# One decoder layer: RWKV, sliding-window attention, memory cross-attention and feed-forward

A Trainium2 kernel in Tile, and a series of changes to it. Each change is traced through the code, then its result is given.

The kernel normalizes 1024 prompt tokens and 8 sample tokens, transposes them through PSUM, and splits them into high and low F32R parts. `in_proj` then forms each projection from three matmuls per 128-row slice. The RWKV branch runs as eight `unit` generators, each covering two head pairs (`e`) over 256 tokens in 64-token chunks, with the running state held in `states` and two attention branches and a feed-forward block around it. Before the feed-forward block, PSUM is divided into tags `mm`, `sm` and `cp` with 3, 3 and 2 slots, while SBUF tiles come from pools whose tags share slots. Tile derives the waits between PE, the Vector, Scalar and GpSimd engines and the DMA queues from the tiles that each instruction reads and writes.

## The inputs

The reference program's inputs, by name, type and shape:

~~~text
x_prompt: float32 [1, 1024, 1024]
x_sample: float32 [8, 1, 1024]
state_rwkv: float32 [1, 8, 8, 64, 64]
state_rwkv_shift: float32 [1, 8, 1792]
cache_swa_k: float32 [1, 8, 128, 2, 64]
cache_swa_v: float32 [1, 8, 128, 2, 64]
cache_mem_k: float32 [1, 8, 256, 4, 128]
cache_mem_v: float32 [1, 8, 256, 4, 128]
mem_prompt: float32 [1, 256, 1024]
norm_mix: float32 [1, 1024]
w_in: float32 [1, 1024, 6144]
rw_mu: float32 [1, 1792]
rw_w0: float32 [1, 512]
rw_w2: float32 [1, 64, 512]
rw_a0: float32 [1, 512]
rw_a2: float32 [1, 64, 512]
rw_g2: float32 [1, 128, 512]
rw_k_k: float32 [1, 512]
rw_k_a: float32 [1, 512]
rw_r_k: float32 [1, 8, 64]
rw_ln_w: float32 [1, 512]
rw_ln_b: float32 [1, 512]
q_norm: float32 [1, 64]
k_norm: float32 [1, 64]
swa_sinks: float32 [1, 8]
mem_norm: float32 [1, 1024]
w_mem_kv: float32 [1, 1024, 1024]
xq_norm: float32 [1, 128]
xk_norm: float32 [1, 128]
w_br_a: float32 [1, 512, 1024]
w_br_b: float32 [1, 512, 1024]
w_br_c: float32 [1, 512, 1024]
w_out: float32 [1, 1024, 1024]
norm_ffn: float32 [1, 1024]
w_up: float32 [1, 1024, 4096]
w_down: float32 [1, 4096, 1024]
~~~

## The kernel

This version passes the check below. Parts that the changes do not touch are left out, as marked.

~~~python
from contextlib import ExitStack
import numpy as np
import concourse.bass as bass
import concourse.tile as tile
from concourse import mybir
from concourse._compat import with_exitstack
F32 = mybir.dt.float32
F32R = mybir.dt.float32r
I32 = mybir.dt.int32
AF = mybir.ActivationFunctionType
ALU = mybir.AluOpType
AX = mybir.AxisListType
PSUM = bass.MemoryType.PSUM
DRAM = bass.MemoryType.DRAM
P = 128
T = 1024
NS = 8
NT = T + NS
D = 1024
KT = D // P
GR = [(0, 384), (384, 384), (768, 264)]
TT = [(i * P, P) for i in range(8)] + [(T, NS)]
RWC = 1792
NRT = RWC // P
Q0, K0, V0, X0, G0 = 1792, 2304, 2432, 2560, 3072
CH = 64
NC_ = T // CH
NEG = -1.0e30
HALF_E = 0.3032653298563167
MAGIC = float(0x5F3759DF)
HQ = NT // 4
CHAIN = {1: 0, 6: 0, 7: 0, 4: 0, 5: 1, 3: 1, 2: 2}
# ... lines 33 to 69 left out
def segments(c0, n):
    out = []
    for g, (s, w) in enumerate(GR):
        a, b = max(c0, s), min(c0 + n, s + w)
        if a < b:
            out.append((g, a - s, a - c0, b - a))
    return out
@with_exitstack
def tile_step(ctx, tc, I, O):
    nc = tc.nc
    V, A, G, PE, SY = nc.vector, nc.scalar, nc.gpsimd, nc.tensor, nc.sync
    cnt = [0]
    def mk(pool, tag, shape, dt=F32, bufs=1):
        cnt[0] += 1
        return pool.tile(list(shape), dt, name=f"{tag}_{cnt[0]}", tag=tag, bufs=bufs)
    cp = ctx.enter_context(tc.tile_pool(name="cp", bufs=1, reuse_waits="tile"))
    ring = ctx.enter_context(tc.tile_pool(name="ring", bufs=1, reuse_waits="tile"))
    hp_, pm_ = ExitStack(), ExitStack()
    hp = hp_.enter_context(tc.tile_pool(name="h", bufs=1, side="right", reuse_waits="tile"))
    pm = pm_.enter_context(tc.tile_pool(name="pm", bufs=1, space=PSUM))
    dr = ctx.enter_context(tc.tile_pool(name="dr", bufs=1, space=DRAM))
    def mm_bank(shape=(P, 512)):
        return mk(pm, "mm", shape, bufs=3)
    def sm_bank(shape=(P, 512)):
        return mk(pm, "sm", shape, bufs=3)
    def cp_bank(shape=(P, 512)):
        return mk(pm, "cp", shape, bufs=2)
    def copy(eng, out, in_):
        if eng is A:
            A.activation(out, in_, AF.Copy)
        else:
            eng.tensor_copy(out, in_)
    def rsqrt(v, y, t):
        V.tensor_scalar(y.bitcast(I32), v.bitcast(I32), 1, None, op0=ALU.logical_shift_right)
        V.tensor_scalar(y.bitcast(I32), y.bitcast(I32), -1.0, MAGIC, op0=ALU.mult, op1=ALU.add)
        for _ in range(3):
            V.tensor_tensor(t, y, y, ALU.mult)
            V.scalar_tensor_tensor(t, t, -0.5, v, ALU.mult, ALU.mult)
            V.scalar_tensor_tensor(y, t, 1.5, y, ALU.add, ALU.mult)
    def const(name, shape):
        t = mk(cp, name, shape)
        SY.dma_start(t, I[name])
        return t
# ... lines 113 to 116 left out
    def columns(rows):
        n = sum(r[1] for r in rows)
        vrow = mk(cp, f"vrow{n}", [n, P])
        at = 0
        for src, m, half in rows:
            if half:
                A.dma_start(vrow[at:at + m, 0:64], src)
                A.dma_start(vrow[at:at + m, 64:128], src)
            else:
                A.dma_start(vrow[at:at + m], src)
            at += m
# ... lines 128 to 133 left out
    def wload(src, a, n):
        st = mk(ring, "wst", [P, a, n], F32, 2)
        SY.dma_start(st, src)
        return st
    def wpiece(src, a, n, pool=None, tag="w", hbufs=2, eng=V, st=None):
        st = wload(src, a, n) if st is None else st
        hi = mk(pool or ring, tag + "h", [P, a, n], F32R, hbufs)
        lo = mk(pool or ring, tag + "l", [P, a, n], F32R, hbufs)
        with ExitStack() as held:
            for op in (hold.pop(0) if hold else ()):
                held.enter_context(tc.issue_after(op.ins))
            A.activation(hi, st, AF.Copy)
            last_lo[:] = [eng.tensor_tensor(lo, st, hi.bitcast(F32), ALU.subtract)]
        return hi, lo
    def dense(out, ws, xs, first=True, last=True):
        n = len(ws)
        for k in range(n):
            (wh, wl), (xh, xl) = ws[k], xs[k]
            PE.matmul(out, lhsT=wh, rhs=xh, start=first and k == 0, stop=False)
            PE.matmul(out, lhsT=wh, rhs=xl, start=False, stop=False)
            end = PE.matmul(out, lhsT=wl, rhs=xh, start=False, stop=last and k == n - 1)
        return end
    w_in = I["w_in"][0].rearrange("(k p) n -> p k n", p=P)
    h = [(mk(hp, f"hh{g}", [P, KT, w], F32R), mk(hp, f"hl{g}", [P, KT, w], F32R)) for g, (s, w) in enumerate(GR)]
    xT_d = mk(dr, "xT", [KT, P, NT])
    start = ExitStack()
    sp = start.enter_context(tc.tile_pool(name="start", bufs=1, reuse_waits="tile"))
    def norm_tile(pool, xt, rows, gain, on_act, put, bufs=3, fast=False):
        ss = mk(pool, "nss", [P, 3], F32, 3)
        sq, hn = mk(pool, "hsq", [P, D]), mk(pool, "hn", [P, D], F32, bufs)
        A.activation(sq[:rows], xt[:rows], AF.Square, accum_out=ss[:rows, 0:1])
        V.tensor_scalar(ss[:rows, 0:1], ss[:rows, 0:1], 1.0 / D, 1e-5, op0=ALU.mult, op1=ALU.add)
        rsqrt(ss[:rows, 0:1], ss[:rows, 1:2], ss[:rows, 2:3])
        (V if fast else G).tensor_tensor(hn[:rows], xt[:rows], gain[:rows], ALU.mult)
        if on_act:
            A.activation(hn[:rows], hn[:rows], AF.Copy, scale=ss[:rows, 1:2])
        else:
            V.tensor_scalar(hn[:rows], hn[:rows], ss[:rows, 1:2], None, op0=ALU.mult)
        for q in range(2):
            b = (sm_bank, cp_bank)[q]([P, 4, P])
            for k in range(4):
                PE.transpose(b[:, k, :rows], hn[:rows, (4 * q + k) * P:(4 * q + k + 1) * P], ident[:rows, :rows])
            put(b, q)
    def put_x(c0, n):
        def put(b, q):
            for g, off, boff, w in segments(c0, n):
                o = (slice(None), slice(4 * q, 4 * q + 4), slice(off, off + w))
                last[:] = (A.activation(h[g][0][o], b[:, :, boff:boff + w], AF.Copy),
                           V.tensor_tensor(h[g][1][o], b[:, :, boff:boff + w], h[g][0][o].bitcast(F32), ALU.subtract))
        return put
    xts, raw = [], []
    for i, (c0, n) in enumerate(TT):
        xt = mk(sp, "xin", [P, D], F32, 9)
        SY.dma_start(xt[:n], I["x_prompt"][0, c0:c0 + n, :] if c0 < T else I["x_sample"].rearrange("b s d -> (b s) d"))
        xts.append(xt)
        if i == 0:
# ... lines 190 to 194 left out
    last, pre = [], {}
    for i, (c0, n) in enumerate(TT):
        norm_tile(sp, xts[i], n, gmix, i in (1, 4, 7), put_x(c0, n), fast=i in (0, 1, 2))
        if i in (2, 5):
            c = 12 + len(pre)
            pre[c * P] = wpiece(None, KT, P, eng=(V, G)[1], st=raw[len(pre)])
    rows = [(I[n][0].rearrange("(a p) -> a p", p=P), m, False) for n, m in (
        ("rw_mu", 14), ("rw_w0", 4), ("rw_a0", 4), ("rw_k_k", 4), ("rw_k_a", 4))]
    rows.append((I["rw_r_k"][0].rearrange("(a h) d -> a (h d)", h=2), 4, False))
    rows += [(I[n][0].rearrange("(a p) -> a p", p=P), m, False) for n, m in (
        ("rw_ln_w", 4), ("rw_ln_b", 4), ("norm_ffn", 8))]
    rows += [(I["q_norm"], 1, True), (I["k_norm"], 1, True), (I["xq_norm"], 1, False)]
    pv = columns(rows)
    def col(c):
        return pv[:, c:c + 1]
    hsel = const("c_hsel", [P, 2])
    evs = [None, None]
    def in_proj(c0, evac):
        if not hold and evs[0] is not None:
            hold.append((evs[0],))
        w = pre.pop(c0, None) or wpiece(w_in[:, :, c0:c0 + P], KT, P, eng=G)
        for g, (s, n) in enumerate(GR):
            b = mm_bank([P, n])
            dense(b, [(w[0][:, k], w[1][:, k]) for k in range(KT)], [(h[g][0][:, k], h[g][1][:, k]) for k in range(KT)])
            op = evac(g, s, n, b)
        evs[:] = evs[1], op
    for (c0, n), xt in zip(TT, xts):
        xr = mk(sp, "xr", [P, KT, P], F32, 9)
        for q in range(2):
            b = (sm_bank, cp_bank)[q]([P, 4, P])
            for k in range(4):
                PE.transpose(b[:, k, :n], xt[:n, (4 * q + k) * P:(4 * q + k + 1) * P], ident[:n, :n])
# ... lines 227 to 231 left out
    def gates(n):
        for _ in range(min(n, len(todo))):
            i = todo.pop(0)
            def evac(g, s, w, b):
                gt = mk(hp, "gt", [P, w], F32, 2)
                op = A.activation(gt, b, AF.Tanh, scale=0.5)
                SY.dma_start(gate_d[i, :, s:s + w], gt)
                return op
            in_proj(G0 + i * P, evac)
# ... lines 241 to 248 left out
    ra = rwa.enter_context(tc.tile_pool(name="rwkva", bufs=1, reuse_waits="tile"))
    rk = rw.enter_context(tc.tile_pool(name="rwkvk", bufs=1, side="right", reuse_waits="tile"))
    zl = mk(rk, "zl", [P, 9, NRT])
    shT = mk(ra, "shT", [P, NS, NRT])
    shr = mk(ra, "shr", [NS * NRT, P])
    SY.dma_start(shr, I["state_rwkv_shift"][0].rearrange("b (t p) -> (b t) p", p=P))
    b = sm_bank([P, NS, NRT])
    PE.transpose(b.rearrange("p a b -> p (a b)"), shr, ident[:NS * NRT, :NS * NRT])
    V.tensor_copy(shT, b)
    gmask = mk(rk, "gmask", [P, P])
    SY.dma_start(gmask, I["c_gmask"])
    xinit = mk(ra, "xinit", [P, 8, 32])
    SY.dma_start(xinit, I["c_xinit"])
    wr = mk(ra, "CK", [P, 2, 512])
    for i, nm in enumerate(("rw_w2", "rw_a2")):
        for o in (0, 64):
            SY.dma_start(wr[o:o + 64, i], I[nm][0])
    wh, wl = mk(ra, "lwh", [P, 2, 512], F32R), mk(ra, "lwl", [P, 2, 512], F32R)
    A.activation(wh, wr, AF.Copy)
    for i in range(2):
        hs, ls = slice(i * 64, i * 64 + 64), slice(64 - i * 64, 128 - i * 64)
        V.tensor_tensor(wl[hs, i], wr[hs, i], wh[hs, i].bitcast(F32), ALU.subtract)
        V.memset(wl[ls, i].bitcast(F32), 0.0)
    g2 = mk(rk, "g2", [P, 512])
    SY.dma_start(g2, I["rw_g2"][0])
    hw0 = mk(rk, "hw0", [P, 12])
    V.tensor_scalar(hw0[:, 0:8], pv[:, C_W0:C_W0 + 8], 0.5, None, op0=ALU.mult)
    V.tensor_scalar(hw0[:, 8:12], pv[:, C_KA:C_KA + 4], -1.0, 1.0, op0=ALU.mult, op1=ALU.add)
    bvs = mk(cp, "bvs", [P, 4, NS])
    gs = mk(cp, "gs", [P, 4, NS])
    states = [[mk(rk, f"st{j}{i}", [P, P]) for i in range(2)] for j in range(4)]
    for j in range(4):
        for i in range(2):
            G.memset(states[j][i], 0.0)
    def rw_proj(mt, out):
        z = mk(ra, "z", [P, NT + 1])
        G.memset(z[:, 0:1], 0.0)
        def evac(g, s, n, b):
            return A.activation(z[:, 1 + s:1 + s + n], b, AF.Copy)
        in_proj(mt * P, evac)
        G.tensor_copy(zl[:, :, mt], z[:, T:T + 9])
        V.tensor_tensor(out[:, 0:T], z[:, 0:T], z[:, 1:T + 1], ALU.subtract)
        V.tensor_tensor(out[:, T:NT], shT[:, :, mt], z[:, T + 1:NT + 1], ALU.subtract)
        V.scalar_tensor_tensor(out, out, col(C_MU + mt), z[:, 1:NT + 1], ALU.mult, ALU.add)
    wd = mk(ra, "AT", [P, NT])
    rw_proj(12, wd)
    A.activation(wd[0:64], wd[0:64], AF.Tanh)
    wx = [mk(ra, f"lx{i}", [P, NT], F32R) for i in range(2)]
    for i in range(2):
        hs, ls = slice(i * 64, i * 64 + 64), slice(64 - i * 64, 128 - i * 64)
        A.activation(wx[i][hs], wd[hs], AF.Copy)
        V.tensor_tensor(wx[i][ls], wd[hs], wx[i][hs].bitcast(F32), ALU.subtract)
    sg = mk(rk, "sg", [P, NT])
    rw_proj(13, sg)
    A.activation(sg, sg, AF.Tanh, scale=0.5)
    V.tensor_scalar(sg, sg, 0.5, 0.5, op0=ALU.mult, op1=ALU.add)
    def pair_proj(j):
        for mt in (4 + j, j, 8 + j):
            zs = mk(ra, "zso", [P, NT])
            rw_proj(mt, zs)
            SY.dma_start(zs_d[mt], zs)
    pair_proj(0)
    mem_ = ExitStack()
    sp = mem_.enter_context(tc.tile_pool(name="mem", bufs=1, side="right", reuse_waits="tile"))
    def put_mem(t):
        def put(b, q):
            o = (slice(None), slice(4 * q, 4 * q + 4), slice(t * P, t * P + P))
            A.activation(hm[0][o], b, AF.Copy)
            V.tensor_tensor(hm[1][o], b, hm[0][o].bitcast(F32), ALU.subtract)
        return put
# ... lines 319 to 330 left out
    for hf in range(2):
# ... lines 332 to 338 left out
        for mt in range(2):
            if hf == 0:
# ... lines 341 to 351 left out
                G.dma_start(mk_d[mt], mkn)
            else:
                mvt = mk(sp, "mvt", [P, 512], F32, 2)
                A.activation(mvt, bb[mt], AF.Copy)
# ... lines 356 to 359 left out
    rp = rw.enter_context(tc.tile_pool(name="rwkvb", bufs=1, side="right", reuse_waits="tile"))
    W, Q4, HN = T // 2, T // 4, NC_ // 2
    WS = W + 2 * NS
    def unit(jj, q):
        u = 4 * jj + q
        t0 = Q4 * q
        end = q == 3
        n = WS if end else W
        tag = f'{jj}{q}'
        pr = slice(2 * jj, 2 * jj + 2)
        js = [slice((2 * jj + e) * P, (2 * jj + e + 1) * P) for e in range(2)]
        spans = [[slice(e * Q4, e * Q4 + Q4)] + ([slice(W + e * NS, W + e * NS + NS)] if end else []) for e in range(2)]
        banks = [(0, W, [(e, slice(e * Q4, e * Q4 + Q4), slice(t0, t0 + Q4)) for e in range(2)])]
        if end:
            banks.append((W, 2 * NS, [(e, slice(e * NS, e * NS + NS), slice(T, NT)) for e in range(2)]))
        zr, zk, zv = [mk(ra, nm, [P, WS]) for nm in ("zr", "zk", "zv")]
        for t, mt in ((zk, 4), (zr, 0), (zv, 8)):
            z = zs_d[mt + 2 * jj:mt + 2 * jj + 2].rearrange("j p n -> p j n")
            SY.dma_start(t[:, 0:W].rearrange("p (j n) -> p j n", j=2), z[:, :, t0:t0 + Q4])
            if end:
                SY.dma_start(t[:, W:n].rearrange("p (j n) -> p j n", j=2), z[:, :, T:NT])
        lw, aa = mk(ra, "lw", [P, WS]), mk(ra, "aa", [P, WS])
        for s, w, cols in banks:
            for x, t in enumerate((lw, aa)):
                b = sm_bank([P, w])
                for e, c, ts in cols:
                    PE.matmul(b[:, c], lhsT=wh[:, x, js[e]], rhs=wx[x][:, ts], start=True, stop=False)
                    PE.matmul(b[:, c], lhsT=wl[:, x, js[e]], rhs=wx[x][:, ts], start=False, stop=True)
                for e, c, ts in cols:
                    i = 4 * x + 2 * jj + e
                    A.activation(t[:, s + c.start:s + c.stop], b[:, c], AF.Tanh, bias=hw0[:, i:i + 1], scale=0.5)
        V.tensor_scalar(lw[:, :n], lw[:, :n], -HALF_E, -HALF_E, op0=ALU.mult, op1=ALU.add)
        V.tensor_scalar(aa[:, :n], aa[:, :n], 0.5, 0.5, op0=ALU.mult, op1=ALU.add)
        if end:
            sv = mk(ra, "sv", [P, 2, 6, NS])
            A.activation(sv[:, :, 1], lw[:, W:n].rearrange("p (j n) -> p j n", j=2), AF.Exp)
        for c in range(HN):
            cs = slice(c * CH, c * CH + CH)
            V.tensor_tensor_scan(lw[:, cs], ones.to_broadcast([P, CH]), lw[:, cs], 0.0, ALU.mult, ALU.add)
        kk, tmp = mk(ra, "kk", [P, WS]), mk(ra, "tmp", [P, WS])
        for e in range(2):
            for c in spans[e]:
                A.activation(tmp[:, c], zk[:, c], AF.Square, scale=col(C_KK + 2 * jj + e))
                A.activation(kk[:, c], zk[:, c], AF.Copy, scale=col(C_KK + 2 * jj + e))
        tl = [(i * P, P) for i in range(4)] + ([(W, 2 * NS)] if end else [])
        sb = sm_bank([P, 2, 2, 5])
        for i, (c0, w) in enumerate(tl):
            PE.matmul(sb[:w, 0, :, i], lhsT=tmp[:, c0:c0 + w], rhs=hsel, start=True, stop=True)
        sn = mk(ra, "sn", [P, 4, 2, 5])
# ... lines 409 to 414 left out
        for e in range(2):
            i = 2 * jj + e
            for c in spans[e]:
                V.tensor_scalar(tmp[:, c], aa[:, c], col(C_KA + i), hw0[:, 8 + i:9 + i], op0=ALU.mult, op1=ALU.add)
        V.tensor_tensor(zk[:, :n], zk[:, :n], tmp[:, :n], ALU.mult)
        for e in range(2):
            for c in spans[e]:
                V.scalar_tensor_tensor(tmp[:, c], zr[:, c], col(C_RK + 2 * jj + e), zk[:, c], ALU.mult, ALU.mult)
        for i, (c0, w) in enumerate(tl):
            PE.matmul(sb[:w, 1, :, i], lhsT=tmp[:, c0:c0 + w], rhs=hsel, start=True, stop=True)
        V.tensor_copy(sn[:, 3, :, 0:4], sb[:, 1, :, 0:4])
# ... lines 426 to 431 left out
        SY.dma_start(b_d[u].rearrange("a h i t -> (a h i) t"), snt)
        rn, bv = mk(ra, "rn", [P, WS]), mk(rp, "bv", [P, WS], F32, 2)
        for i, t in enumerate((rn, bv)):
            for hh in range(2):
                SY.dma_start(t[hh * 64:hh * 64 + 64, :n],
                             b_d[u, i, hh].rearrange("i t -> (i t)")[:n].partition_broadcast(64))
        V.tensor_tensor(kk[:, :n], kk[:, :n], rn[:, :n], ALU.mult)
        V.tensor_tensor(bv[:, :n], bv[:, :n], zv[:, :n], ALU.mult)
        V.tensor_tensor(aa[:, :n], aa[:, :n], kk[:, :n], ALU.mult)
        if end:
# ... lines 442 to 445 left out
            PE.transpose(b, sv.rearrange("p e a b -> p (e a b)"), ident)
            svt = mk(ra, "shr", [NS * NRT, P])[0:12 * NS]
            A.activation(svt, b, AF.Copy)
            for e in range(2):
                SY.dma_start(svec_d.rearrange("a b n -> (a b) n")[:, js[e]], svt[e * 6 * NS:(e + 1) * 6 * NS])
        def ch(t):
            return t[:, 0:W].rearrange("p (c t) -> p c t", t=CH)
        gc = mk(rp, "gc", [P, HN], F32, 2)
        ex = tmp[:, 0:HN * (CH + 1)].rearrange("p (c t) -> p c t", c=HN)
        G.memset(ex[:, :, 0:1], 1.0)
        A.activation(ex[:, :, 1:CH + 1], ch(lw), AF.Exp)
        A.activation(lw[:, 0:W], lw[:, 0:W], AF.Exp, scale=-1.0)
        G.tensor_copy(gc, ex[:, :, CH])
        BR, CK = mk(rp, "BR", [P, HN, 2, CH], F32, 2), mk(ra, "CK", [P, HN, 2, CH])
        V.scalar_tensor_tensor(BR[:, :, 0], ch(kk), -1.0, ex[:, :, 0:CH], ALU.mult, ALU.mult)
        V.tensor_tensor(CK[:, :, 0], ch(aa), ch(lw), ALU.mult)
        V.tensor_tensor(BR[:, :, 1], ch(zr), ex[:, :, 1:CH + 1], ALU.mult)
        V.tensor_tensor(CK[:, :, 1], ch(zk), ch(lw), ALU.mult)
        yield
        GM = mk(rp, "GM", [P, HN, 2, P], F32, 2)
        for c4 in range(2):
            bb = [sm_bank([P, 4, P]), sm_bank([P, 4, P])]
            for i in range(4):
                for hh in range(2):
                    hs = slice(hh * 64, hh * 64 + 64)
                    PE.matmul(bb[hh][:, i], lhsT=CK[hs, 4 * c4 + i].rearrange("p a t -> p (a t)"),
                              rhs=BR[hs, 4 * c4 + i].rearrange("p a t -> p (a t)"), start=True, stop=True)
            for hh in range(2):
                V.tensor_tensor(GM[:, 4 * c4:4 * c4 + 4, hh], bb[hh], gmask.unsqueeze(1).to_broadcast([P, 4, P]), ALU.mult)
        gm = GM.rearrange("p c h t -> p (c h) t")
        for k in range(2):
            ks = slice(32 * k, 32 * k + 32)
            SY.dma_start(a_d[u, :, k].rearrange("m s t -> s m t"), gm[ks, :, ks])
        for x in range(2):
            xs_ = slice(4 * x, 4 * x + 4)
            G.tensor_tensor(CK[:, xs_].rearrange("p c a t -> p c (a t)"), CK[:, xs_].rearrange("p c a t -> p c (a t)"),
                            gc[:, xs_].unsqueeze(2).to_broadcast([P, 4, P]), ALU.mult)
        CKT, UV = mk(rp, "CKT", [P, HN, P], F32, 2), mk(rp, "UV", [P, HN, P], F32, 2)
        for x in range(2):
            b = sm_bank([P, 4, P])
            for i in range(4):
                PE.transpose(b[:, i], CK[:, 4 * x + i].rearrange("p a t -> p (a t)"), ident)
            A.activation(CKT[:, 4 * x:4 * x + 4], b, AF.Copy)
        b = sm_bank([P, 4, P])
        for i in range(4):
            PE.transpose(b[:, i], zv[:, i * P:(i + 1) * P], ident)
        for par in range(2):
            A.activation(UV[64:128].rearrange("p (c e) v -> p c e v", e=2)[:, :, par], b[par * 64:par * 64 + 64], AF.Copy)
        XW = mk(rp, "XW", [64, 16, 32])
        V.transpose(XW[32:64], gm[0:32, :, 32:64])
        AT = mk(ra, "AT", [P, NT])[:, :1024].rearrange("p (s t) -> p s t", t=32)
        SY.dma_start(AT, a_d[u].rearrange("m k s t -> (m k) s t").unsqueeze(0).to_broadcast([4, 32, 32, 32]))
        X = mk(rp, "X", [P, 8, 32])
        V.tensor_copy(X, xinit)
        for s in range(31):
            r, w = s // 4 + 1, 31 - s
            xt = mk(ra, "xt", [P, 80])
            o = xt[:, :r * w].rearrange("p (a b) -> p a b", b=w)
            V.tensor_tensor(o, X[:, 0:r, s:s + 1].to_broadcast([P, r, w]), AT[:, s:s + 1, s + 1:].to_broadcast([P, r, w]),
                            ALU.mult)
            V.tensor_tensor(X[:, 0:r, s + 1:], X[:, 0:r, s + 1:], o, ALU.add)
        yield
        SY.dma_start(x_d[u].rearrange("m k (c q) t -> q (m k) c t", q=4), X)
        for k in range(2):
            ks = slice(32 * k, 32 * k + 32)
            SY.dma_start(gm[ks, :, ks], x_d[u, :, k].rearrange("m c t -> c m t"))
        V.transpose(XW[0:32], gm[0:32, :, 0:32])
        XP = mk(rp, "Y", [32, 16, 32])
        for x in range(2):
            b = cp_bank([P, 4, 64])
            for i in range(8):
                two = slice(2 * i, 2 * i + 2)
                o = b[i % 2 * 64:i % 2 * 64 + 64, i // 2]
                if x == 0:
                    PE.matmul(o, lhsT=XW[32:64, two].rearrange("p m t -> p (m t)"), rhs=gm[32:64, two, 32:64],
                              start=True, stop=True)
                else:
                    PE.matmul(o, lhsT=XW[0:32, two].rearrange("p m t -> p (m t)"), rhs=XP[:, two],
                              start=True, stop=True)
            for k in range(4):
                o = gm[0:32, k::4, 32:64] if x else XP[:, k::4]
                A.activation(o, b[32 * k:32 * k + 32, :, k % 2 * 32:k % 2 * 32 + 32], AF.Copy)
        Y = mk(rp, "Y", [P, 4, P])
        UVc = UV.rearrange("p (e c) v -> p e c v", e=2)
        Yc = Y.rearrange("p (e i) v -> p e i v", e=2)
        half = [slice(0, 64), slice(64, 128)]
        both = [(e, hh, half[hh]) for hh in range(2) for e in range(2)]
        for cc in range(4):
            ST = [states[2 * jj + e] for e in range(2)]
            S, S2 = [t[cc % 2] for t in ST], [t[(cc + 1) % 2] for t in ST]
            cs = [cc, 4 + cc]
            pp = cp_bank([P, 2, P])
            PE.matmul(pp[:, 0], lhsT=BR[:, cs[0]].rearrange("p a t -> p (a t)"), rhs=S[0], start=True, stop=True)
            for a in range(2):
                PE.matmul(pp[half[1 - a], 1], lhsT=BR[:, cs[1], a], rhs=S[1], start=False, stop=True, skip_group_check=True)
            for e, hh, hs in both:
                PE.matmul(pp[half[e], e, hs], lhsT=GM[64:128, cs[e], hh, 0:64], rhs=UV[64:128, cs[e], hs], start=False,
                          stop=True, skip_group_check=True)
            pt = mk(rp, "pt", [64, 2, P], F32, 2)
            for e in range(2):
                A.activation(pt[:, e], pp[half[e], e], AF.Copy)
            pz = cp_bank([P, 512])
            pu, ps = pz[:, 0:P], pz[:, 2 * P:3 * P].rearrange("p (e v) -> p e v", e=2)
            for e, hh, hs in both:
                PE.matmul(pu[half[e], hs], lhsT=GM[0:64, cs[e], hh, 0:64], rhs=pt[:, e, hs], start=True, stop=True)
            for e in range(2):
                A.activation(UVc[0:64, e, cc], pu[half[e]], AF.Copy)
            for e in range(2):
                for hh, hs in enumerate(half):
                    PE.matmul(ps[hs, e], lhsT=CKT[:, cs[e], hs], rhs=UV[:, cs[e], hs], start=True, stop=True)
            for e, hh, hs in both:
                V.scalar_tensor_tensor(S2[e][hs, hs], S[e][hs, hs], gc[hs, cs[e]:cs[e] + 1], ps[hs, e], ALU.mult, ALU.add)
            for e, hh, hs in both:
                PE.matmul(pp[half[1 - e], e, hs], lhsT=GM[:, cs[e], hh, 64:128], rhs=UV[:, cs[e], hs], start=False, stop=True,
                          skip_group_check=True)
            for e in range(2):
                A.activation(Yc[half[cc % 2], e, cc // 2], pp[half[1 - e], e], AF.Copy)
        if end:
            b = cp_bank([P, 2, P])
            for e in range(2):
                PE.transpose(b[:, e], states[2 * jj + e][0], ident)
            so = mk(rp, "so", [P, 2, 64])
            for hh in range(2):
                hs = slice(hh * 64, hh * 64 + 64)
                A.activation(so[hs], b[hs, :, hs], AF.Copy)
            for e in range(2):
                i = 4 * jj + 2 * e
                SY.dma_start(O[2][0, 0, i:i + 2].rearrange("h v k -> (h v) k"), so[:, e])
        st = mk(rp, "gst", [P, 8, 6])
        ag = mk(rp, "gag", [P, 8, 2])
        for i in range(8):
            V.bn_stats(st[:, i], Y[:, i // 2, (i % 2) * 64:(i % 2) * 64 + 64])
            V.bn_aggr(ag[:, i], st[:, i])
        vv = mk(rp, "gvv", [P, 3, 8])
        V.tensor_scalar(vv[:, 0], ag[:, :, 1], 64e-5, None, op0=ALU.add)
        rsqrt(vv[:, 0], vv[:, 1], vv[:, 2])
        for i in range(8):
            ys = Y[:, i // 2, (i % 2) * 64:(i % 2) * 64 + 64]
            V.tensor_scalar(ys, ys, ag[:, i, 0:1], vv[:, 1, i:i + 1], op0=ALU.subtract, op1=ALU.mult)
        b = cp_bank([P, 4, P])
        for i in range(4):
            PE.transpose(b[:, i], Y[:, i], ident)
        b = b.rearrange("p a t -> p (a t)")
        for e in range(2):
            c = spans[e][0]
            V.scalar_tensor_tensor(bv[:, c], b[:, c], col(C_LW + 2 * jj + e), bv[:, c], ALU.mult, ALU.add)
        for s, w, cols in banks:
            b = cp_bank([P, w])
            for e, c, ts in cols:
                PE.matmul(b[:, c], lhsT=g2[:, js[e]], rhs=sg[:, ts], start=True, stop=True)
            if s == 0:
                for e, c, ts in cols:
                    V.scalar_tensor_tensor(bv[:, c], bv[:, c], col(C_LB + 2 * jj + e), b[:, c], ALU.add, ALU.mult)
            else:
                V.tensor_copy(gs[:, pr], b.rearrange("p (j n) -> p j n", j=2))
        st = SY.dma_start(oa_d[pr, :, t0:t0 + Q4].rearrange("j p n -> p j n"), bv[:, 0:W].rearrange("p (j n) -> p j n", j=2))
        with tc.issue_after(st.ins):
            for i, nm in enumerate(("cache_swa_k", "cache_swa_v")):
                SY.dma_start(O[10 + i][0, u, 0:P - 1], I[nm][0, u, 1:P])
    def flush(gen):
        for _ in gen:
            pass
    units = [unit(jj, q) for jj in range(2) for q in range(4)]
    FILL = [lambda: pair_proj(2), lambda: pair_proj(3)] + [lambda i=i: gates((2, 2, 2, 2, 2)[i]) for i in range(5)]
    next(units[0])
# ... lines 611 to 624 left out
    xa = ms_.enter_context(tc.tile_pool(name="xatta", bufs=1, reuse_waits="tile"))
# ... lines 626 to 630 left out
        def evac(g, s, n, b):
            A.activation(xsq[:, s:s + n], b, AF.Square)
            return A.activation(xg[:, s:s + n], b, AF.Copy, scale=col(C_XN))
# ... lines 634 to 636 left out
        G.tensor_copy(xs[:, :, hd], xg[:, T:NT])
        G.tensor_copy(xsqs[:, :, hd], xsq[:, T:NT])
        sb = sm_bank([P, 8])
        for i in range(8):
            PE.matmul(sb[:, i:i + 1], lhsT=xsq[:, i * P:(i + 1) * P], rhs=ones, start=True, stop=True)
        sn = mk(xa, "xsn", [P, 4, 8], F32, 4)
        V.tensor_scalar(sn[:, 0], sb, 1.0 / P, 1e-5, op0=ALU.mult, op1=ALU.add)
        rsqrt(sn[:, 0], sn[:, 1], sn[:, 2])
        V.tensor_scalar(sn[:, 1], sn[:, 1], P ** -0.5, None, op0=ALU.mult)
        V.tensor_scalar(sn[:, 3], sn[:, 1], -1.0, None, op0=ALU.mult)
        return xh, xl, sn
    gates(1)
    heads = [xhead(0)]
    flush(prev)
    heads += [xhead(hd) for hd in range(1, 4)]
    gates(1)
    b = sm_bank([9 * NRT, P])
    PE.transpose(b, zl.rearrange("p a b -> p (a b)"), ident)
    zlt = mk(rp, "X", [9 * NRT, P])
    V.tensor_copy(zlt, b)
    G.dma_start(O[3].rearrange("a b (t p) -> (a b t) p", p=P), zlt[0:NRT])
    G.dma_start(O[9].rearrange("a b (t p) -> (a b t) p", p=P), zlt[NRT:])
    rw.close()
    smp_ = ExitStack()
    xm = smp_.enter_context(tc.tile_pool(name="xsmp", bufs=1, side="right", reuse_waits="tile"))
    xp = ms_.enter_context(tc.tile_pool(name="xattb", bufs=1, side="right", reuse_waits="tile"))
    def xunit(hd, u, xh, xl, sn):
        b = cp_bank([P, 2, 256])
        for a in range(2):
            ts = slice((2 * u + a) * P, (2 * u + a + 1) * P)
            pins[0] = dense(b[:, a], [(xh[:, ts], xl[:, ts])], [(mkT[0][:, hd], mkT[1][:, hd])])
        mx = mk(xp, "mx", [P, 4, 2], F32, 6)
        pins[1] = V.tensor_reduce(mx[:, 0], b, AX.X, ALU.max)
        V.tensor_tensor(mx[:, 1], mx[:, 0], sn[:, 3, 2 * u:2 * u + 2], ALU.mult)
        e = mk(xp, "e", [P, 2, 256], F32, 5)
        for a in range(2):
            A.activation(e[:, a], b[:, a], AF.Exp, bias=mx[:, 1, a:a + 1], scale=sn[:, 1, 2 * u + a:2 * u + a + 1],
# ... lines 674 to 693 left out
    def skewed(units, lag=(0, 1, 2)):
        live, now = [], 0
        def advance():
            for q in list(live):
                if now - q[1] in lag and next(q[0], "end") == "end":
                    live.remove(q)
        for g in units:
# ... lines 701 to 721 left out
    def rwkv_sample():
# ... lines 723 to 730 left out
        def bk(i):
            return vec[:, i].unsqueeze(1).to_broadcast([P, 8, 64])
# ... lines 733 to 753 left out
        Y = mk(xm, "kc", [NS, 512], F32, 5)
        SY.dma_start(Y, ys_d)
        st = mk(xm, "gst", [NS, 8, 6])
        ag = mk(xm, "gag", [NS, 8, 2])
        for i in range(8):
            V.bn_stats(st[:, i], Y[:, i * 64:i * 64 + 64])
            V.bn_aggr(ag[:, i], st[:, i])
        vv = mk(xm, "gvv", [NS, 3, 8])
        V.tensor_scalar(vv[:, 0], ag[:, :, 1], 64e-5, None, op0=ALU.add)
# ... lines 763 to 775 left out
    def xunits():
        for hd in range(4):
            for u in range(4):
                yield xunit(hd, u, *heads[hd])
                side_step(smp, 1)
            gates((1, 1, 1, 1)[hd])
    def xsample():
# ... lines 783 to 826 left out
        for i in range(NS):
            for mt in range(2):
# ... lines 829 to 835 left out
                if mt == 0:
                    V.tensor_copy(ocs[:, :, i], b)
                else:
                    V.tensor_tensor(ocs[:, :, i], ocs[:, :, i], b, ALU.add)
        SY.dma_start(oc_d[:, :, T:NT].rearrange("h p n -> p h n"), ocs)
    def both():
        r, x = rwkv_sample(), xsample()
        for _ in r:
            next(x, None)
            yield
            next(x, None)
            yield
        for _ in x:
            yield
    smp = both()
    pins = [None, None]
    def side_step(gen, n=1):
        with tc.issue_after(pins[0].ins), tc.issue_after(pins[1].ins):
            for _ in range(n):
                next(gen, None)
# ... lines 856 to 859 left out
    ba = swe.enter_context(tc.tile_pool(name="swaa", bufs=1, reuse_waits="tile"))
    bp = sw.enter_context(tc.tile_pool(name="swab", bufs=1, side="right", reuse_waits="tile"))
# ... lines 862 to 875 left out
    def rope(t):
        for hh in (0, 64):
            SY.dma_start(rot[hh:hh + 8], t[hh + 8:hh + 16])
            SY.dma_start(rot[hh + 8:hh + 16], t[hh:hh + 8])
        V.tensor_tensor(rot, rot, rsn, ALU.mult)
        V.tensor_tensor(t, t, rc, ALU.mult)
        V.tensor_tensor(t, t, rot, ALU.add)
# ... lines 883 to 895 left out
    def evac_k(g, s, n, b):
        A.activation(ksq[:, s:s + n], b, AF.Square)
        return A.activation(kf[:, s:s + n], b, AF.Copy, scale=col(C_KN))
# ... lines 899 to 910 left out
    KH, KL = mk(bp, "KH", [P, 2, T], F32R), mk(bp, "KL", [P, 2, T], F32R)
# ... lines 912 to 920 left out
    def evac_v(g, s, n, b):
        return A.activation(vf[:, s:s + n], b, AF.Copy)
    in_proj(V0, evac_v)
    G.tensor_copy(vn, vf[:, T:NT])
    VB = mk(bp, "VB", [P, 8, 2, 2, 64], F32R)
# ... lines 926 to 948 left out
    def qtile(j):
        kv = j // 2
        qf, qsq = mk(ba, "qf", [P, NT], F32, 2), mk(ba, "qsq", [P, NT])
        def evac(g, s, n, b):
            A.activation(qsq[:, s:s + n], b, AF.Square)
            return A.activation(qf[:, s:s + n], b, AF.Copy, scale=col(C_QN))
# ... lines 955 to 957 left out
        QH = mk(bp, "QH", [P, 2, T], F32R, 2)
# ... lines 959 to 1012 left out
    def qunits():
        tiles = [qtile(0)]
        for j in range(4):
            if j < 3:
                tiles.append(qtile(j + 1))
            else:
                flush(smp)
                swe.close()
                ep.append(early.enter_context(tc.tile_pool(name="branch", bufs=1, reuse_waits="tile")))
# ... lines 1022 to 1115 left out
    def split_out(pool, d, x=""):
        oh, ol = [mk(pool, f"o{c}{x}", [P, 4, NT], F32R) for c in "hl"]
        for j in range(4):
            st = mk(ring, "wst", [P, NT], F32, 2)
            SY.dma_start(st, d[j])
            with tc.issue_after(pins[1].ins):
                A.activation(oh[:, j], st, AF.Copy)
                V.tensor_tensor(ol[:, j], st, oh[:, j].bitcast(F32), ALU.subtract)
        return oh, ol
# ... lines 1125 to 1130 left out
    mp = br_.enter_context(tc.tile_pool(name="merge", bufs=1, reuse_waits="tile"))
# ... lines 1132 to 1135 left out
    mg = mg_.enter_context(tc.tile_pool(name="merged", bufs=1, side="right", reuse_waits="tile"))
# ... lines 1137 to 1164 left out
    def sbuf(name, side=None):
        st = ctx.enter_context(ExitStack())
        return st, st.enter_context(tc.tile_pool(name=name, bufs=1, side=side, reuse_waits="tile"))
    pz = ctx.enter_context(tc.tile_pool(name="pz", bufs=1, space=PSUM))
    cb = [sbuf("cb0")[1], None]
    pp = sbuf("pp")[1]
    def bank(c):
        return mk(pz, f"z{c}", [P, 2, 512], bufs=1 if c else 2)
    def low(lo, x, hi):
        V.tensor_tensor(lo, x, hi.bitcast(F32), ALU.subtract)
    def parts(t):
        return t.rearrange("p (l s n) -> p l s n", l=2, s=2)
    right = {}
    def factor(key, s, i, x):
        hi, lo = mk(cb[s], f"h{i}", [P, HQ], F32R, 4), mk(cb[s], f"l{i}", [P, HQ], F32R, 4)
        A.activation(hi, x, AF.Copy)
        low(lo, x, hi)
        right[key, s, i] = hi, lo
    def sums(b11, b12, b21, b22, t1, t2, eng):
        eng.tensor_tensor(t1, b12, b11, ALU.subtract)
        eng.tensor_tensor(t2, b22, t1, ALU.subtract)
        eng.tensor_tensor(b12, b22, b12, ALU.subtract)
        return {1: b11, 5: t1, 6: t2, 2: b21, 3: b22, 7: b12, 4: b21}
    def put_all(f, put, eng):
        for i in (1, 5, 6, 2, 3, 7, 4):
            if i == 4:
                eng.tensor_tensor(f[4], f[2], f[6], ALU.subtract)
            put(i, f[i])
# ... lines 1193 to 1235 left out
        def norm(m):
            V.scalar_tensor_tensor(x[m], x[m], col(C_FN + m), rb, ALU.mult, ALU.mult)
        def blocks(k):
            return [x[m][:, l] for m in (k, k + 4) for l in range(2)]
# ... lines 1240 to 1279 left out
    def ubt(shape=(P, 2, HQ)):
        cnt_u[0] += 1
        return mk(ub[cnt_u[0] % len(ub)], "ub", shape, F32, 4)
# ... lines 1283 to 1295 left out
        def add(u, i, x, y, op):
            s = ws[u, i] = mk(pp, "sw", [P, len(keys(u)), P], F32, 3)
            k = 0
            for q in raw[u]:
                v, w = [block(q, *z) if type(z) is tuple else None for z in (x, y)]
                n = (v if v is not None else w).shape[1]
                v, w = [z[:, k:k + n] if b is None else b for z, b in ((x, v), (y, w))]
                G.tensor_tensor(s[:, k:k + n], v, w, op)
                k += n
        def segs(t, u, x):
            if type(x) is not tuple:
                return [(t, x)]
            out, k = [], 0
            for b in raw[u]:
                v = block(b, *x)
                out.append((t[:, k:k + v.shape[1]], v))
                k += v.shape[1]
            return out
# ... lines 1314 to 1348 left out
        def release(u, i):
            free.append(left[u, i][1])
            fill()
# ... lines 1352 to 1371 left out
    def load_up(u):
        t = [mk(*((wsx[1], "wsx") if u % 2 else (ring, "wst")), [P, KT, P], F32, 2) for _ in range(2)]
        for i in range(2):
            SY.dma_start(t[i], wup[:, :, (2 * u + i) * P:(2 * u + i + 1) * P])
        return [t]
    def done_up(u, i, z, ss):
# ... lines 1378 to 1393 left out
        if ss.stop == 2:
            SY.dma_start(parts(u_d[2 * u + a])[:, l], us[u, i])
    def feed(r, early=False):
        b = []
        for j in range(2):
            for l in range(2):
                b.append(ubt())
                SY.dma_start(b[-1], parts(u_d[2 * r + j])[:, l])
        t1, t2 = [mk(tf[1], "tf", [P, 2, HQ], F32, 4) if early else ubt() for _ in range(2)]
        feeds[r] = sums(*b, t1, t2, G)
    def feed_put(r):
        def put(i, x):
            for s in range(2):
                factor(("u", r), s, i, x[:, s])
        return put
    def after_up(u, i):
        if u == 13 and i == 4:
            feed(0, True)
            feed(1, True)
        if u == 15:
            for r in range(2):
                f = feeds[r]
                feed_put(r)(i, f[i])
                if i == 2:
                    G.tensor_tensor(f[4], f[2], f[6], ALU.subtract)
    norm = second_norm(1)
    def lead(n):
        if n in (1, 4):
            next(norm)
        if n == 5:
            for _ in norm:
                pass
            wo1_.close()
            ub.append(sbuf("ub2")[1])
            wsx[:] = sbuf("wsx")
            tf[:] = sbuf("tf", "right")
# ... lines 1430 to 1435 left out
    def load_x1(n):
        if len(x1) == 2:
            for st in (tf[0], up_, pb_):
                st.close()
            dp.append(sbuf("down1", "right")[1])
            ub.append(sbuf("ub3", "right")[1])
        for m in range(len(x1), len(x1) + n):
            x1.append(mk(dp[-1], f"x{m}", [P, NT]))
            SY.dma_start(x1[m], x1_d[m])
    SZ = (2, 3, 3, 3, 3, 2)
    pairs = [range(sum(SZ[:c]), sum(SZ[:c + 1])) for c in range(len(SZ))]
    def load_dn(u):
        r, c = pairs[u // 4], u % 4 * 256
        t = [mk(ring, "wst", [P, 4, 256], F32, 2)]
        SY.dma_start(t[0], wdn[:, 2 * r[0]:2 * r[0] + 4, c:c + 256])
        if len(r) == 3:
            t.append(mk(dp[1], "wx", [P, 2, 256], F32, 2))
            SY.dma_start(t[1], wdn[:, 2 * r[2]:2 * r[2] + 2, c:c + 256])
        return t
    def done_dn(u, i, z, ss):
        a, l = {1: (0, 0), 2: (0, 0), 5: (1, 1), 7: (1, 1), 6: (0, 1), 3: (0, 1), 4: (1, 0)}[i]
        c = parts(x1[2 * (u % 4) + a])[:, l]
        V.tensor_tensor(c, z, c, ALU.add)
    fq = []
    def feeding(r):
        feed(r)
        f = feeds[r]
        for i in (1, 5, 6, 2, 3, 7, 4):
            if i == 4:
                G.tensor_tensor(f[4], f[2], f[6], ALU.subtract)
            feed_put(r)(i, f[i])
            yield True
# ... lines 1468 to 1510 left out
_INS = ["x_prompt", "x_sample", "state_rwkv", "state_rwkv_shift", "cache_swa_k", "cache_swa_v", "cache_mem_k",
# ... lines 1512 to 1514 left out
_OUTS = [(1, 1024, 1024), (8, 1, 1024), (1, 1, 8, 64, 64), (1, 1, 1792), (1, 1, 128, 2, 64), (1, 1, 128, 2, 64),
         (1, 1, 256, 4, 128), (1, 1, 256, 4, 128), (1, 8, 8, 64, 64), (1, 8, 1792), (1, 8, 128, 2, 64),
         (1, 8, 128, 2, 64)]
def kernel(**inputs):
# ... lines 1519 to 1522 left out
    for name, a in list({n: inputs[n] for n in _INS}.items()) + list(consts().items()):
        a = np.ascontiguousarray(a)
        arrays[f"in_{name}"] = a
        ins[name] = nc.dram_tensor(f"in_{name}", a.shape, mybir.dt.from_np(a.dtype), kind="ExternalInput").ap()
    for i, shape in enumerate(_OUTS):
        outs.append(nc.dram_tensor(f"out_{i}", shape, F32, kind="ExternalOutput").ap())
# ... lines 1529 to 1533 left out
~~~

## The check

Each version is built for the chip and then run in the instruction-level simulator with its race detector on. The run must end, and the outputs must be finite and agree with the reference within bounds. A version can fail by a data race (a PSUM bank conflict among them), a semaphore race, a deadlock, NaN or inf, wrong values, a read of memory that it has not written, or a refusal by the build. The simulator fills memory that was never written with NaN and refuses most reads of bytes that still belong to an earlier tile. Tile gives a tile its slot at its first write; tiles of one tag take their slots in the order in which the code first writes them, while other ready work may be reordered; a deadlock over slots is found when the kernel is built.

## Change 1, to the kernel above

~~~diff
--- before.py
+++ after.py
@@ -268,7 +268,7 @@
     for i in range(2):
         hs, ls = slice(i * 64, i * 64 + 64), slice(64 - i * 64, 128 - i * 64)
         V.tensor_tensor(wl[hs, i], wr[hs, i], wh[hs, i].bitcast(F32), ALU.subtract)
-        V.memset(wl[ls, i].bitcast(F32), 0.0)
+        V.tensor_tensor(wl[ls, i], wr[ls, i], wr[ls, i], ALU.subtract)
     g2 = mk(rk, "g2", [P, 512])
     SY.dma_start(g2, I["rw_g2"][0])
     hw0 = mk(rk, "hw0", [P, 12])
~~~

The rows of `wl` that were zeroed by a `V.memset` through an F32 view are now written as `wr[ls, i]` minus itself by `V.tensor_tensor`. Two things are to be checked: whether the result written to `wl[ls, i]` is an exact zero in a form the F32R matmuls accept, and whether every element of `wr[ls, i]` is loaded and finite before the subtraction reads it.

The line just above already writes `wl[hs, i]` with `V.tensor_tensor` and `ALU.subtract`, so the new line gives the other 64 partitions the same engine, operation and F32R output type. Both of its inputs are the one pattern `wr[ls, i]`, so they start on the same partition. A finite value minus itself is exactly 0, and F32R holds 0 without rounding. The matmul on `wl[:, x, js[e]]` therefore weighs the `ls` rows of `wx[x]` by zero, as its sum requires.

The loops over `i` and `for o in (0, 64)` issue four DMAs of 64 partitions by 512 columns, which fill all of `wr`, shape `[P, 2, 512]`. `ls` is 64 to 127 for `i` = 0 and 0 to 63 for `i` = 1, so both are loaded. The same values enter `wh` on all 128 rows and are multiplied there, so finite sums already rest on finite weights.

Tile makes the subtraction wait for the DMAs. The single `CK` slot passes to a `unit` only after this read of `wr`, as after any other.

Verdict: it passes the check.

Result: the version passed the check.

## Change 2, on top of change 1

~~~diff
--- before.py
+++ after.py
@@ -274,9 +274,11 @@
     hw0 = mk(rk, "hw0", [P, 12])
     V.tensor_scalar(hw0[:, 0:8], pv[:, C_W0:C_W0 + 8], 0.5, None, op0=ALU.mult)
     V.tensor_scalar(hw0[:, 8:12], pv[:, C_KA:C_KA + 4], -1.0, 1.0, op0=ALU.mult, op1=ALU.add)
+    one64 = mk(rk, "one64", [P, CH])
+    V.memset(one64, 1.0)
     bvs = mk(cp, "bvs", [P, 4, NS])
     gs = mk(cp, "gs", [P, 4, NS])
-    states = [[mk(rk, f"st{j}{i}", [P, P]) for i in range(2)] for j in range(4)]
+    states = [[mk(rk, f"st{j}{i}", [P, 64]) for i in range(2)] for j in range(4)]
     for j in range(4):
         for i in range(2):
             G.memset(states[j][i], 0.0)
@@ -535,9 +537,12 @@
             S, S2 = [t[cc % 2] for t in ST], [t[(cc + 1) % 2] for t in ST]
             cs = [cc, 4 + cc]
             pp = cp_bank([P, 2, P])
-            PE.matmul(pp[:, 0], lhsT=BR[:, cs[0]].rearrange("p a t -> p (a t)"), rhs=S[0], start=True, stop=True)
-            for a in range(2):
-                PE.matmul(pp[half[1 - a], 1], lhsT=BR[:, cs[1], a], rhs=S[1], start=False, stop=True, skip_group_check=True)
+            for hh in range(2):
+                hs = half[hh]
+                for a in range(2):
+                    for e in range(2):
+                        PE.matmul(pp[half[a ^ e], e, hs], lhsT=BR[hs, cs[e], a], rhs=S[e][hs], start=hh == 0 and e == 0,
+                                  stop=True, skip_group_check=True)
             for e, hh, hs in both:
                 PE.matmul(pp[half[e], e, hs], lhsT=GM[64:128, cs[e], hh, 0:64], rhs=UV[64:128, cs[e], hs], start=False,
                           stop=True, skip_group_check=True)
@@ -553,24 +558,21 @@
             for e in range(2):
                 for hh, hs in enumerate(half):
                     PE.matmul(ps[hs, e], lhsT=CKT[:, cs[e], hs], rhs=UV[:, cs[e], hs], start=True, stop=True)
-            for e, hh, hs in both:
-                V.scalar_tensor_tensor(S2[e][hs, hs], S[e][hs, hs], gc[hs, cs[e]:cs[e] + 1], ps[hs, e], ALU.mult, ALU.add)
+            for e in range(2):
+                V.scalar_tensor_tensor(S2[e], S[e], gc[:, cs[e]:cs[e] + 1], ps[:, e], ALU.mult, ALU.add)
             for e, hh, hs in both:
                 PE.matmul(pp[half[1 - e], e, hs], lhsT=GM[:, cs[e], hh, 64:128], rhs=UV[:, cs[e], hs], start=False, stop=True,
                           skip_group_check=True)
             for e in range(2):
                 A.activation(Yc[half[cc % 2], e, cc // 2], pp[half[1 - e], e], AF.Copy)
         if end:
-            b = cp_bank([P, 2, P])
+            b = cp_bank([64, 2, P])
             for e in range(2):
                 PE.transpose(b[:, e], states[2 * jj + e][0], ident)
-            so = mk(rp, "so", [P, 2, 64])
-            for hh in range(2):
-                hs = slice(hh * 64, hh * 64 + 64)
-                A.activation(so[hs], b[hs, :, hs], AF.Copy)
-            for e in range(2):
-                i = 4 * jj + 2 * e
-                SY.dma_start(O[2][0, 0, i:i + 2].rearrange("h v k -> (h v) k"), so[:, e])
+            so = mk(rp, "so", [64, 2, P])
+            A.activation(so, b, AF.Copy)
+            i = 4 * jj
+            SY.dma_start(O[2][0, 0, i:i + 4].rearrange("h v k -> v h k"), so.rearrange("v e (h k) -> v (e h) k", h=2))
         st = mk(rp, "gst", [P, 8, 6])
         ag = mk(rp, "gag", [P, 8, 2])
         for i in range(8):
@@ -652,7 +654,7 @@
     gates(1)
     b = sm_bank([9 * NRT, P])
     PE.transpose(b, zl.rearrange("p a b -> p (a b)"), ident)
-    zlt = mk(rp, "X", [9 * NRT, P])
+    zlt = mk(rp, "zlt", [9 * NRT, P])
     V.tensor_copy(zlt, b)
     G.dma_start(O[3].rearrange("a b (t p) -> (a b t) p", p=P), zlt[0:NRT])
     G.dma_start(O[9].rearrange("a b (t p) -> (a b t) p", p=P), zlt[NRT:])
~~~

The `states` tiles shrink to 64 columns, with per-head state matmuls, a merged update and output, a new `one64`, and `zlt` under its own tag. Two things are to be checked: whether the `O[2]` store from `so` puts each head's block in its place, and whether the `start` flags clear each half of `pp` before any product there that must be kept.

The transpose of `states[2 * jj + e][0]` puts v on 64 partitions and `hh * 64 + k` on the columns of `b[:, e]`. In `so`, `"v e (h k) -> v (e h) k"` numbers the blocks 2e + hh, and `O[2][0, 0, i:i + 4]` with `i = 4 * jj` lists heads in that order. The store is right.

With `hh` = 0, the pair `a` = 0, `e` = 1 writes `pp[64:128, 1, 0:64]` unflagged. Next `a` = 1, `e` = 0 sets `start` on the same partitions, which clears the written-bits of the whole bank there. The later `GM` matmul overwrites that `BR` product. This fault shows only when values are compared.

A break comes sooner. The last `hh` = 0 matmul takes `BR` and `S[1]` from partitions 0 to 63; the next, with `hh` = 1, takes `BR` and `S[0]` from 64 to 127. Both write partitions 0 to 63 of `pp`'s bank, with no wait between. The Trainium skill, "PSUM — Partial Sum Buffer", says different row tiles may not use one bank together and software must order them. They race.

Verdict: it fails with a data race.

Result: the version failed with a data race.

~~~text
PsumBankConflict: PSUM bank conflict (core 0): PE WRITE(cp_355_2270) and the earlier PE WRITE(cp_355_2270) both use PSUM bank 3, partitions 0-31, and nothing orders them: the earlier instruction is PE instruction #1286 and engine PE is only synchronized with PE instructions through #1269. PSUM collision: two Tensor Engine matmuls from different row tiles (stationary operands at SBUF partitions 0 and 64, tiling mode 64x64) write the same PSUM bank quadrant (partitions 0-63 and 0-63) without ordering. The PE array runs different row tiles of one tiling mode concurrently; on trn2 this is NRT error 1004 (PSUM_COLLISION) at 4 or more fp32 columns per matmul and silently wrong sums at 1-2 columns. Order the two with a semaphore wait, or put them on different banks. (neuron-cc's scheduler fences such pairs, in a pass concourse does not run; Tile serializes the accesses to each PSUM bank.)
[cut]
~~~

## Change 3, on top of change 1

~~~diff
--- before.py
+++ after.py
@@ -535,24 +535,21 @@
             S, S2 = [t[cc % 2] for t in ST], [t[(cc + 1) % 2] for t in ST]
             cs = [cc, 4 + cc]
             pp = cp_bank([P, 2, P])
-            PE.matmul(pp[:, 0], lhsT=BR[:, cs[0]].rearrange("p a t -> p (a t)"), rhs=S[0], start=True, stop=True)
-            for a in range(2):
-                PE.matmul(pp[half[1 - a], 1], lhsT=BR[:, cs[1], a], rhs=S[1], start=False, stop=True, skip_group_check=True)
+            for e in range(2):
+                PE.matmul(pp[:, e], lhsT=BR[:, cs[e]].rearrange("p a t -> p (a t)"), rhs=S[e], start=e == 0, stop=True,
+                          skip_group_check=e > 0)
             for e, hh, hs in both:
-                PE.matmul(pp[half[e], e, hs], lhsT=GM[64:128, cs[e], hh, 0:64], rhs=UV[64:128, cs[e], hs], start=False,
+                PE.matmul(pp[0:64, e, hs], lhsT=GM[64:128, cs[e], hh, 0:64], rhs=UV[64:128, cs[e], hs], start=False,
                           stop=True, skip_group_check=True)
             pt = mk(rp, "pt", [64, 2, P], F32, 2)
-            for e in range(2):
-                A.activation(pt[:, e], pp[half[e], e], AF.Copy)
+            A.activation(pt, pp[0:64], AF.Copy)
             pz = cp_bank([P, 512])
-            pu, ps = pz[:, 0:P], pz[:, 2 * P:3 * P].rearrange("p (e v) -> p e v", e=2)
+            pu, ps = pz[0:64, 0:2 * P].rearrange("p (e v) -> p e v", e=2), pz[:, 2 * P:3 * P].rearrange("p (e v) -> p e v", e=2)
             for e, hh, hs in both:
-                PE.matmul(pu[half[e], hs], lhsT=GM[0:64, cs[e], hh, 0:64], rhs=pt[:, e, hs], start=True, stop=True)
-            for e in range(2):
-                A.activation(UVc[0:64, e, cc], pu[half[e]], AF.Copy)
-            for e in range(2):
-                for hh, hs in enumerate(half):
-                    PE.matmul(ps[hs, e], lhsT=CKT[:, cs[e], hs], rhs=UV[:, cs[e], hs], start=True, stop=True)
+                PE.matmul(pu[:, e, hs], lhsT=GM[0:64, cs[e], hh, 0:64], rhs=pt[:, e, hs], start=True, stop=True)
+            A.activation(UVc[0:64, :, cc], pu, AF.Copy)
+            for e, hh, hs in both:
+                PE.matmul(ps[hs, e], lhsT=CKT[:, cs[e], hs], rhs=UV[:, cs[e], hs], start=True, stop=True)
             for e, hh, hs in both:
                 V.scalar_tensor_tensor(S2[e][hs, hs], S[e][hs, hs], gc[hs, cs[e]:cs[e] + 1], ps[hs, e], ALU.mult, ALU.add)
             for e, hh, hs in both:
~~~

Both values of `e` now share one row layout in `pp`, `pu` takes 64 partitions and 256 columns, and the copies to `pt` and `UVc` are merged. Two things are to be checked: whether the `pp[half[1 - e], e]` rows used by the closing `GM` matmuls and `Yc` copies hold the `BR[:, cs[e], 1]` product, and whether `pu` and `ps` occupy disjoint columns of `pz`.

`BR[:, cs[e]].rearrange("p a t -> p (a t)")` as `lhsT` puts `a` = 0 on rows 0 to 63 and `a` = 1 on rows 64 to 127, now for both values of `e`. The `GM[64:128, ...]` products are added to rows 0 to 63, and `pt` copies those rows. The closing lines are unchanged: they add into `pp[half[1 - e], e, hs]` and copy `pp[half[1 - e], e]` to `Yc`. For `e` = 0 that is rows 64 to 127, the `a` = 1 product. For `e` = 1 it is rows 0 to 63, which hold the `BR[:, cs[1], 0]` product plus the first `GM` sum. The `BR[:, cs[1], 1]` product sits unread in rows 64 to 127.

`pu` takes columns 0 to 255 of `pz` on 64 partitions and `ps` columns 256 to 383, so they are disjoint. Each product there is one matmul, so its flag harms none.

`pt`, `UVc` and `S2` are therefore right, and the state stays correct. The `e` = 1 half of `Y` is wrong in every chunk, and it passes through the group normalization into `bv` and `oa_d` for the prompt tokens.

Verdict: it gives wrong values.

Result: the version gave wrong values.

~~~text
output 0 (1, 1024, 1024): relative error 3.267e-01 (under 2e-2 is asked for); farthest at (0, 64, 156): -172.88601684570312 for 211.3660430908203
output 1 (8, 1, 1024): relative error 1.390e-06 (under 2e-2 is asked for); farthest at (2, 0, 930): -136.2360382080078 for -136.23660278320312
output 2 (1, 1, 8, 64, 64): relative error 5.651e-06 (under 2e-2 is asked for); farthest at (0, 0, 5, 37, 6): -4.324379920959473 for -4.324435234069824
output 3 (1, 1, 1792): relative error 4.971e-07 (under 2e-2 is asked for); farthest at (0, 0, 1621): -2.0959086418151855 for -2.0959060192108154
output 4 (1, 1, 128, 2, 64): relative error 4.422e-07 (under 2e-2 is asked for); farthest at (0, 0, 85, 1, 50): 116.32807159423828 for 116.32830047607422
[cut]
~~~
